# A change to a kernel

A Trainium2 kernel in Tile. Each change is traced through the code before it is run; then its result is given, and at the end why.

## The inputs

From the reference program:

~~~python
D_MODEL = 1024
BATCH = 1
SEQ = 1024
DEPTH = 1
CTX_LEN = 256
GRID_W = 64
D_CONV = 1024
CONV_W = 3
N_HEADS = 8
DK = 64
DV = 128
D_MLSTM = N_HEADS * DV
D_FF = 4 * D_MODEL
CHUNK = 128
N_DIR = 2
N_BRANCH = 2
EPS = 1e-6
STATE_SPLITS = (N_HEADS * DK, D_MLSTM, N_DIR * N_HEADS, N_DIR * N_HEADS)
REST_SPLITS = (N_HEADS * DK, D_MLSTM, D_CONV, D_CONV, D_CONV, N_BRANCH * D_MODEL)
COL_SPLITS = STATE_SPLITS + REST_SPLITS
D_IN = sum(COL_SPLITS)
N_STATE_COLS = sum(STATE_SPLITS)
COL_OFFSETS = tuple(np.cumsum(COL_SPLITS)[:-1].tolist())
STATE_OFFSETS = tuple(np.cumsum(STATE_SPLITS)[:-1].tolist())
F_GATE_OFFSET = N_HEADS * DK + D_MLSTM + N_DIR * N_HEADS
kernel_name = "hybrid_conv_mlstm_prefix_dit"
_drawn_inputs = setup_inputs
def setup_inputs(seed: int = 0) -> dict:
    key = jax.random.key(seed)
    ks = jax.random.split(key, 20)
    def nrm(k, shape, s):
        return jax.random.normal(k, shape, jnp.float32) * s
    b_in = nrm(ks[7], (DEPTH, D_IN), 0.02)
    b_in = b_in.at[:, F_GATE_OFFSET:F_GATE_OFFSET + N_DIR * N_HEADS].add(
        jnp.tile(jnp.linspace(3.0, 6.0, N_HEADS), N_DIR))
    return {
        "x": nrm(ks[0], (BATCH, SEQ, D_MODEL), 1.0),
        "c": nrm(ks[1], (BATCH, D_MODEL), 1.0),
        "ctx": nrm(ks[2], (BATCH, CTX_LEN, D_MODEL), 1.0),
        "c_ctx": nrm(ks[3], (D_MODEL,), 1.0),
        "w_mod": nrm(ks[4], (DEPTH, D_MODEL, 6 * D_MODEL), 0.5 * D_MODEL ** -0.5),
        "b_mod": nrm(ks[5], (DEPTH, 6 * D_MODEL), 0.02),
        "norm1_w": 1.0 + nrm(ks[6], (DEPTH, D_MODEL), 0.02),
        "w_in": nrm(ks[8], (DEPTH, D_MODEL, D_IN), D_MODEL ** -0.5),
        "b_in": b_in,
        "conv_w": nrm(ks[9], (DEPTH, CONV_W, D_CONV), 0.5),
        "mlstm_norm_w": 1.0 + nrm(ks[10], (DEPTH, D_MLSTM), 0.02),
        "w_conv_out": nrm(ks[11], (DEPTH, D_CONV, D_MODEL), D_CONV ** -0.5),
        "w_mlstm_out": nrm(ks[12], (DEPTH, D_MLSTM, D_MODEL), D_MLSTM ** -0.5),
        "w_out": nrm(ks[13], (DEPTH, D_MODEL, D_MODEL), D_MODEL ** -0.5),
        "norm2_w": 1.0 + nrm(ks[14], (DEPTH, D_MODEL), 0.02),
        "w_ff1": nrm(ks[15], (DEPTH, D_MODEL, D_FF), D_MODEL ** -0.5),
        "w_ff2": nrm(ks[16], (DEPTH, D_FF, D_MODEL), D_FF ** -0.5),
        "final_norm_w": 1.0 + nrm(ks[17], (D_MODEL,), 0.02),
    }
def setup_inputs(seed=0):
    import zlib
    import numpy as np
    out = dict(_drawn_inputs(seed))
    spreads = {}
    factors = {'ctx': 24.792,
     'c_ctx': 27.344,
     'norm1_w': 6.798,
     'mlstm_norm_w': 64.0,
     'norm2_w': 48.784,
     'final_norm_w': 8.045,
     'w_mlstm_out': 3.082}
    for name, (base, spread) in spreads.items():
        noise = np.random.default_rng([zlib.crc32(name.encode()), seed]).standard_normal(out[name].shape)
        drawn = base * np.exp(spread * noise) if base else spread * noise
        out[name] = __import__('jax').numpy.asarray(drawn.astype(out[name].dtype))
    for name, factor in factors.items():
        out[name] = (out[name] * factor).astype(out[name].dtype)
    return out
~~~

## The kernel

This version passes the check below. Parts that the changes do not touch are left out, as marked.

~~~python
from contextlib import ExitStack
import concourse.bass as bass
import concourse.tile as tile
from concourse import mybir
from concourse._compat import with_exitstack
F32 = mybir.dt.float32
F32R = mybir.dt.float32r
AF = mybir.ActivationFunctionType
ALU = mybir.AluOpType
PSUM = bass.MemoryType.PSUM
P = 128
D = 1024
KT = 8
T = 1024
TT = 8
NCTX = 2
H = 8
NF = 32
EPS = 1e-6
NPG = 37
NPG2 = 4
PUMP = 1300.0
F32N = (1, 2, 3, 4, 5, 8)
LO_G = (1, 4, 5, 6, 9, 11, 12, 15)
ORDER = (
# ... lines 26 to 32 left out
MOD_RATE = 0.16
YC = 448
U_K, U_Q, U_O, U_X, U_GC, U_GB, U_MA, U_MB = 0, 4, 8, 16, 24, 32, 40, 48
NUNIT = 56
COLS = {}
# ... lines 38 to 41 left out
NCOL = _off
CST = {}
# ... lines 44 to 49 left out
NCST = _off
@with_exitstack
def tile_block(ctx: ExitStack, tc: tile.TileContext, x, cx, w_mod1, w_mod, w_v0, w_v, w_unit, w_conv, w_mls, w_o, w_f1, w_f2, cols_d, rows_d, cst_d, out):
# ... lines 53 to 55 left out
        def __init__(self, e):
            self.e = e
        def __getattr__(self, name):
            f = getattr(self.e, name)
            def call(*a, **kw):
                i = f(*a, **kw)
                if pinned[0]:
                    tc.keep_in_program_order(i)
                return i
            return call
    V, A, G, PE, SY = Engine(nc.vector), Engine(nc.scalar), Engine(nc.gpsimd), Engine(nc.tensor), nc.sync
    cpool = ctx.enter_context(tc.tile_pool(name="cpool", bufs=1))
    dpool = ctx.enter_context(tc.tile_pool(name="dpool", bufs=1, space=bass.MemoryType.DRAM))
    pg = ctx.enter_context(tc.tile_pool(name="pg", bufs=NPG))
    ws = ctx.enter_context(tc.tile_pool(name="ws", bufs=2))
    def store(dst, src):
        nc.gpsimd.dma_start(dst, src)
    def dma(dst, src, pin=True):
        i = SY.dma_start(dst, src)
        if pin:
            tc.keep_in_program_order(i)
    uid = [0]
    def nm(s):
        uid[0] += 1
        return f"{s}_{uid[0]}"
    def page(shape, dt=F32, name="pg"):
        return pg.tile(shape, dt, tag="pg", name=nm(name))
    def half(name):
        return ws.tile([P, 512], F32, tag="half", name=nm(name), bufs=4)
    cols = cpool.tile([P, NCOL], F32, name="cols")
    cst0 = cpool.tile([P, NCST0], F32, name="cst0")
    cst1 = page([P, NCST - NCST0], name="cst1")
    def col(name, i=0, n=1):
        o = COLS[name][0] + i
        return cols[:, o : o + n]
    def C(name):
        o, n = CST[name]
        if o < NCST0:
            return cst0[:, o : o + n]
        return cst1[:, o - NCST0 : o - NCST0 + n]
    ident, flip = C("ident"), C("flip")
    mask = C("mask").rearrange("p (d t) -> p d t", d=2)
    def split(src, hi, lo, eng_hi=None, eng_lo=None, pin=False):
        p, pinned[0] = pinned[0], pinned[0] or pin
        V.tensor_copy(hi, src) if eng_hi is V else A.activation(hi, src, AF.Copy)
        (eng_lo or G).tensor_tensor(lo, src, hi.bitcast(F32), op=ALU.subtract)
        pinned[0] = p
    def load_w_now(src, eng_lo=None, eng_hi=None):
        n = 1024
        st = ws.tile([P, n], F32, tag="wst", name=nm("wst"))
        dma(st, src, pin=False)
        hi = ws.tile([P, n], F32R, tag="whi", name=nm("whi"))
        lo = ws.tile([P, n], F32R, tag="wlo", name=nm("wlo"))
        split(st, hi, lo, eng_hi, eng_lo)
        return hi, lo
    stream, ready = [], []
    def fetch(n=1):
        while stream and len(ready) < n:
            ready.append(load_w_now(*stream.pop(0)))
    def take():
        fetch(1)
        w = ready.pop(0)
        fetch(1)
        return w
    pumps = []
    credit = [0.0]
    def pump_one():
        while pumps:
            try:
                next(pumps[0])
                return
            except StopIteration:
                pumps.pop(0)
    def pump(ns):
        credit[0] += ns
        while credit[0] >= PUMP:
            credit[0] -= PUMP
            pump_one()
    def keep(f):
        def call(*a, **kw):
            p, pinned[0] = pinned[0], True
            f(*a, **kw)
            pinned[0] = p
        return call
    def drain():
        while pumps:
            pump_one()
    dma(cols, cols_d)
    ps_es = ExitStack()
    wm = ps_es.enter_context(tc.tile_pool(name="wm", bufs=2))
    psg = ctx.enter_context(tc.tile_pool(name="psg", bufs=3, space=PSUM))
    psm = ps_es.enter_context(tc.tile_pool(name="psm", bufs=1, space=PSUM))
    psg2, turn = [], [0]
    def bank(tag="g"):
        if tag == "g":
            pool = psg
            if psg2:
                pool = (psg, psg2[0])[turn[0] % 8 > 2]
                turn[0] += 1
            return pool.tile([P, 512], F32, tag="g", name=nm("psg"))
        return psm.tile([P, 512], F32, tag=tag, name=nm("ps" + tag), bufs=2 if tag == "o" else 1)
    sig = cpool.tile([P, 16], F32, name="sig")
    A.activation(sig, col("c2", 0, 16), AF.Sigmoid)
    sil = cpool.tile([P, 8, 2], F32, name="sil")
    V.tensor_tensor(sil, col("c2", 0, 16).rearrange("p (v k) -> p k v", v=2), sig.rearrange("p (v k) -> p k v", v=2), op=ALU.mult)
    silr = cpool.tile([P, 8, 4], F32R, name="silr")
    V.tensor_copy(silr[:, :, 0:2], sil)
    V.tensor_tensor(silr[:, :, 2:4], sil, silr[:, :, 0:2].bitcast(F32), op=ALU.subtract)
    sil4 = cpool.tile([P, 8, 4], F32, name="sil4")
    V.memset(sil4, 0.0)
    V.tensor_copy(sil4[:, :, 0:2], sil)
    eps_c = cpool.tile([P, 1], F32, name="eps_c")
# ... lines 168 to 170 left out
    def wide(st, eng_hi=None, eng_lo=None):
        hi, lo = page([P, 1024], F32R, "whi"), page([P, 1024], F32R, "wlo")
        split(st, hi, lo, eng_hi, eng_lo, pin=True)
        return hi, lo
    def load_wide(src, **kw):
        st = page([P, 1024], name="wst")
        dma(st, src)
        return wide(st, **kw)
    def load_wide_s(src, **kw):
        st = ws.tile([P, 1024], F32, tag="wst", name=nm("wst"))
        dma(st, src)
        return wide(st, **kw)
    dma(cst0, cst_d[:, :NCST0])
    def rstd_of(xt, scratch):
        ss = ws.tile([P, 1], F32, tag="ss", name=nm("ss"))
        keep(A.activation)(scratch, xt, AF.Square, accum_out=ss)
        sd = ws.tile([P, 1], F32, tag="sd", name=nm("sd"))
        A.activation(sd, ss, AF.Sqrt, bias=eps_c, scale=1.0 / D)
        rs = ws.tile([P, 1], F32, tag="rs", name=nm("rs"))
        V.reciprocal(rs, sd)
        return rs
    def transposed(tiles, k):
        b = bank(("m0", "o", "m1", "o")[k % 4])
        for j, t in enumerate(tiles):
            PE.transpose(b[:, j * P : (j + 1) * P], xs[t][:, k * P : (k + 1) * P], ident)
        return b[:, : len(tiles) * P]
    comb = ws.tile([4, 2], F32, tag="comb", name="comb", bufs=1)
# ... lines 198 to 200 left out
    mod1 = cpool.tile([P, 2, 2, 8], F32, name="mod1")
    bmod1 = col("bmod", 0, 16).rearrange("p (s k) -> p s k", s=2)
    def mod_load(n):
        w = page([P, 1024], name="wmod")
        dma(w, w_mod1[n // 2, n % 2])
        if n in F32N:
            return [(sil4, w)]
        hi, lo = [page([P, 1024], F32R, t_) if n % 2 else ws.tile([P, 1024], F32R, tag=t_, name=nm(t_)) for t_ in ("whi", "wlo")]
        A.activation(hi, w, AF.Copy)
        lows["o", n] = lambda: (G if n in LO_G else V).tensor_tensor(lo, w, hi.bitcast(F32), op=ALU.subtract)
        return [(silr, hi), (silr, lo)]
    def mod_rows(k):
        b = bank("o")[0:4, 0:256]
        for n in (2 * k, 2 * k + 1):
            ops = loads.pop(n)
            for j in range(4):
                for i, (a, w_) in enumerate(ops):
                    PE.matmul(b, a[:, 4 * (n % 2) + j, :], w_[:, j * 256 : j * 256 + 256], start=n % 2 == 0 and j == 0 and i == 0, stop=n % 2 == 1 and j == 3 and i == len(ops) - 1)
        return b
    def mod_cols(k, r):
        for s_ in range(2):
            PE.matmul(mcol[:, 4 * k + 2 * s_ : 4 * k + 2 * s_ + 2], r[:, s_ * P : (s_ + 1) * P], comb, start=True, stop=True)
        V.tensor_tensor(mod1[:, :, :, k], mcol[:, 4 * k : 4 * k + 4].rearrange("p (s v) -> p v s", s=2), bmod1[:, :, k][:, None, :].to_broadcast([P, 2, 2]), op=ALU.add)
        V.tensor_scalar(mod1[:, :, 1, k], mod1[:, :, 1, k], 1.0, col("n1", k), op0=ALU.add, op1=ALU.mult)
    hh_ = [page([P, T], F32R, "hh") for _ in range(KT)]
    hl_ = [page([P, T], F32R, "hl") for _ in range(KT)]
    def modulate(src, hi, sh, sc, i, keep=None):
        tmp = keep if keep is not None else half("mtmp")[:, : src.free_size()]
        if i % 2 and keep is None:
            A.activation(tmp, src, AF.Identity, bias=sh, scale=sc)
        else:
            V.tensor_scalar(tmp, src, sc, sh, op0=ALU.mult, op1=ALU.add)
        if hi is not None:
            A.activation(hi, tmp, AF.Copy)
        return tmp
    def modulate_split(src, hi, lo, sh, sc, i, keep=None):
        tmp = modulate(src, hi, sh, sc, i, keep)
        if hi is not None:
            (G if i % 2 else V).tensor_tensor(lo, tmp, hi.bitcast(F32), op=ALU.subtract)
    def cs_(k):
        return slice((k % 4) * 256, (k % 4) * 256 + 256)
    PASS = ((0, 0), (0, 1), (1, 0))
    def gemm_unit(w, act, rate=1.0):
        o = [bank(), bank()]
        for hf in range(2):
            for k in range(KT):
                for i, (a, b) in enumerate(PASS):
                    PE.matmul(o[hf], w[a][:, k * P : (k + 1) * P], act[b][k][:, hf * 512 : hf * 512 + 512], start=k == 0 and i == 0, stop=k == KT - 1 and i == 2)
                pump(650 * rate)
        return o
    hT = (hh_, hl_)
    def gemm_k(w, act, hf, o, k):
        for i, (a, b) in enumerate(PASS):
            for w_, o_ in zip(w, o):
                PE.matmul(o_, w_[a][:, k * P : (k + 1) * P], act[b][k][:, hf * 512 : hf * 512 + 512], start=k == 0 and i == 0, stop=k == KT - 1 and i == 2)
    def gemm_half(w, act, hf, o):
        for k in range(KT):
            gemm_k(w, act, hf, o, k)
    kb8 = cpool.tile([P, 4], F32, name="kb8")
    V.tensor_scalar(kb8, col("unit_b", U_K, 4), 0.125, None, op0=ALU.mult)
    def evac_k(p, kT, o, hf):
        A.activation(kT[:, hf * 512 : hf * 512 + 512], o, AF.Identity, bias=kb8[:, p : p + 1], scale=0.125)
    def evac_q(p, q2, o, hf):
        for hh in range(2):
            for dd in range(2):
                A.activation(
                    q2[hf][dd * 64 : dd * 64 + 64, hh, :], o[hh * 64 : hh * 64 + 64, :],
                    AF.Identity, bias=col("unit_b", U_Q + p)[hh * 64 : hh * 64 + 64, :],
                )
# ... lines 270 to 280 left out
    gb = wm.tile([P, 32], F32, name="gb", bufs=1)
    dma(gb, rows_d[0:1, 1024:1056].to_broadcast([P, 32]))
    gz = wm.tile([P, 2, 160], F32, tag="e", name="gz", bufs=3)
    def v_out(p):
        vb = wm.tile([P, 256], F32, tag="vb", name=nm("vb"), bufs=1)
        dma(vb, rows_d[0:1, p * 256 : p * 256 + 256].to_broadcast([P, 256]), pin=p == 0)
        va = [page([P, 2, 4, 129], name="va") for _ in range(2)]
        vc = wm.tile([P, 2, 2, 129], F32, tag="vc", name=nm("vc"), bufs=1)
        for t_ in (*va, vc):
            G.memset(t_[:, :, :, 128:129], 1.0)
        return va, vc, vb
    def load_v0(i):
        kn = min(3, KT - 3 * i)
        st = ws.tile([P, 1024], F32, tag="wst", name=nm("v0s"))[:, :864].rearrange("p (k n) -> p k n", n=288)
        dma(st[:, :kn, :], w_v0[:, 3 * i : 3 * i + kn, :])
        hi, lo = [ws.tile([P, 3, 288], F32R, tag=t_, name=nm(t_)) if i < 2 else page([P, 3, 288], F32R, t_) for t_ in ("whi", "wlo")]
        A.activation(hi[:, :kn, :], st[:, :kn, :], AF.Copy)
        lows["b", i] = lambda: V.tensor_tensor(lo[:, :kn, :], st[:, :kn, :], hi[:, :kn, :].bitcast(F32), op=ALU.subtract)
        return [(hi[:, k, :], lo[:, k, :]) for k in range(kn)]
    def begin_v(p):
        wts = []
        fetch(2)
        for _ in range(2):
            hi, lo = [w.rearrange("p (k n) -> p k n", n=256) for w in ready.pop(0)]
            wts += [(hi[:, k, :], lo[:, k, :]) for k in range(4)]
            fetch(1)
        return *v_out(p), wts, 256
    def chunk_v(p, c, vs):
        _, _, _, wts, n = vs
        o = bank()
        for k in range(KT):
# ... lines 312 to 316 left out
            for i, (a, b) in enumerate(((0, 0), (0, 1), (1, 0))):
                PE.matmul(o[:, :n], acts[a], wts[k][b], start=k == 0 and i == 0, stop=k == KT - 1 and i == 2)
            if k % 4 == 3:
                pump(1300)
        return o
    def chunk_out(p, c, vs, o):
        va, vc, vb, _, _ = vs
        dst = va[c // 4][:, :, c % 4, 0:128] if c < 8 else vc[:, :, c - 8, 0:128]
        V.tensor_tensor(dst, o[:, 0:256].rearrange("p (h v) -> p h v", h=2), vb.rearrange("p (h v) -> p h v", h=2), op=ALU.add)
        if p == 0:
            for i in range(2):
                gd_ = (gz[:, i, 0:128].rearrange("p (d c h) -> p d c h", d=2, c=8)[:, :, c] if c < 8 else gz[:, i, 128:160].rearrange("p (d c h) -> p d c h", d=2, c=2)[:, :, c - 8])
                s_ = slice(i * 16, i * 16 + 16)
                V.tensor_tensor(gd_, o[:, 256 + i * 16 : 272 + i * 16].rearrange("p (d h) -> p d h", d=2), gb[:, s_].rearrange("p (d h) -> p d h", d=2), op=ALU.add)
    def proj_v(p):
        vs = begin_v(p)
        for c in (8, 9, 0, 1, 2, 3, 4, 5, 6, 7):
            chunk_out(p, c, vs, chunk_v(p, c, vs))
            if c == 5:
                fetch(1)
        return vs[:2]
    def proj_k(p):
# ... lines 339 to 346 left out
        for k in range(KT):
            for i, (a, b) in enumerate(PASS):
                PE.matmul(o[:, :256], w[a][:, k * P : (k + 1) * P], (hch, hcl)[b][k // 4][:, cs_(k)], start=k == 0 and i == 0, stop=k == KT - 1 and i == 2)
        pump(2600)
        A.activation(kcT, o[:, :256], AF.Identity, bias=kb8[:, p : p + 1], scale=0.125)
        return kT, kcT
    def proj_q(p):
        q2 = [page([P, 2, 512], name="q2") for _ in range(2)]
        o = gemm_unit(take(), hT)
        for hf in range(2):
            evac_q(p, q2, o[hf], hf)
        return q2
    gt = {n_: cpool.tile([P, 160 if n_ == "a" else 128], F32, name="gt_" + n_) for n_ in ("a", "wk", "gd")}
    ga = gt["a"]
    gv = {n_: t_[:, 0:128].rearrange("p (d c h) -> p d c h", d=2, c=8) for n_, t_ in gt.items()}
    wkc = cpool.tile([P, 2, 2, 8], F32, name="wkc")
    md = cpool.tile([P, 8, 8], F32, name="md")
    hsT = [None] * H
    nmd = dpool.tile([2, P, P], F32, name="nmd")
    nmv = nmd.rearrange("i (d c h) t -> i d c h t", d=2, c=8)
    def gates():
        IF = cst1[:, 0:256]
# ... lines 369 to 372 left out
        def small(n):
            i = next(i for i in range(3) if used[i] + n <= 1024)
            used[i] += n
            return sm[i][:, used[i] - n : used[i]]
# ... lines 377 to 417 left out
        at = small(128)
# ... lines 419 to 474 left out
    wqz = [wm.tile([P, 2, 2, 128], F32, name=f"wqz{i}", bufs=1) for i in range(2)]
    for t_ in wqz:
        G.memset(t_, 0.0)
    def mlstm(p, va, vc, kT, kcT, q2):
        h0 = 2 * p
        cs = [page([P, 2, 4, 129], name="cs") for _ in range(2)]
        def C_(t, c):
            return t[c // 4][:, :, c % 4, :]
        def weighted_k(src, wk):
            kt_ = bank("u")
            PE.transpose(kt_[:, 0:128], src, ident)
            kw = wm.tile([P, 2, 2, 64], F32, tag="kw", name=nm("kw"))
            V.tensor_tensor(
                kw, kt_[:, 0:128].rearrange("p (h k) -> p h k", h=2)[:, :, None, :].to_broadcast([P, 2, 2, 64]),
                wk.rearrange("p d h -> p h d")[:, :, :, None].to_broadcast([P, 2, 2, 64]), op=ALU.mult)
            return kw.rearrange("p h d k -> p h (d k)")
# ... lines 491 to 509 left out
        def prep(c):
            e = wm.tile([P, 2, 2, 128], F32, tag="e", name=nm("e"), bufs=3)
            dma(e, nmv[0, :, c, h0 : h0 + 2, :].unsqueeze(0).to_broadcast([P, 2, 2, 128]), pin=False)
            w = wm.tile([P, 2, 128], F32, tag="w", name=nm("w"))
# ... lines 514 to 524 left out
        def scores(c, e):
            sd = []
            for hh in range(2):
                lo_ = slice(hh * 64, hh * 64 + 64)
                mt = bank(("m0", "m1")[hh])
                PE.matmul(mt[:, 0:128], kT[lo_, c * P : (c + 1) * P], q2[c // 4][lo_, hh, (c % 4) * P : (c % 4) * P + P], start=True, stop=True)
                sdt = wm.tile([P, 2, 128], F32, tag="sdt", name=nm("sdt"), bufs=3)
                keep(V.tensor_tensor)(sdt, mt[:, None, 0:128].to_broadcast([P, 2, 128]), e[:, :, hh], op=ALU.mult)
                sd.append(sdt)
            return sd
# ... lines 535 to 545 left out
        ssq = wm.tile([P, 2, 8], F32, tag="ssq", name=nm("ssq"), bufs=2)
        for c in range(8):
# ... lines 548 to 561 left out
            for hh in range(2):
                o2 = ots[hh][:, 0:258].rearrange("p (d v) -> p d v", d=2)
                dn = wm.tile([P, 2], F32, tag="dn", name=nm("dn"))
                V.tensor_tensor(dn, o2[:, :, 128], gv["gd"][:, :, c, h0 + hh], op=ALU.max)
                V.scalar_tensor_tensor(dn, o2[:, :, 128], -1.0, dn, op0=ALU.mult, op1=ALU.max)
                rcp = wm.tile([P, 2], F32, tag="rcp", name=nm("rcp"))
# ... lines 568 to 571 left out
                sq = wm.tile([P, 128], F32, tag="sq", name=nm("sq"), bufs=1)
# ... lines 573 to 594 left out
    TILES = (range(4), range(4, 8), range(8, 10))
    def feat(g, k):
        v, sl = (0, slice(g * 512, g * 512 + 512)) if g < 2 else (1, cs_(k))
        hi, lo = (hh_[k], hl_[k]) if g < 2 else (hch[k // 4], hcl[k // 4])
        return hi[:, sl], lo[:, sl], mod1[:, v, 0, k : k + 1], mod1[:, v, 1, k : k + 1]
    def load(t):
        xs[t] = page([P, D], name="x")
        dma(xs[t], x[t * P : (t + 1) * P, :] if t < 8 else cx[(t - 8) * P : (t - 7) * P, :])
    def square(t):
        xh = page([P, D], name="xh")
        ss = ws.tile([P, 1], F32, tag="ss", name=nm("ss"))
        A.activation(xh, xs[t], AF.Square, accum_out=ss)
        sd = ws.tile([P, 1], F32, tag="sd", name=nm("sd"))
        A.activation(sd, ss, AF.Sqrt, bias=eps_c, scale=1.0 / D)
        made["h", t] = xh, sd
    def hat(t):
        xh, sd = made.pop(("h", t))
        rs = ws.tile([P, 1], F32, tag="rs", name=nm("rs"))
        V.reciprocal(rs, sd)
        V.tensor_scalar(xh, xs[t], rs, None, op0=ALU.mult)
        xs[t] = xh
    def item(i):
# ... lines 617 to 647 left out
        elif op == "w":
            st = ws.tile([P, 1024], F32, tag="wst", name=nm("wst"))
# ... lines 650 to 681 left out
    def evac2(o, f):
        for hf in range(2):
            f(o[hf], slice(hf * 512, hf * 512 + 512))
# ... lines 685 to 690 left out
        def f(b, s):
            sg = half("sg")
            A.activation(sg, b, AF.Sigmoid, bias=col("unit_b", U_O + h))
            V.tensor_tensor(sg, sg, hsT[h][:, s], op=ALU.mult)
            split(sg, hi[:, s], lo[:, s], eng_lo=V)
# ... lines 696 to 701 left out
    B = (Bh, Bl)
    ps_es.close()
    psg2.append(ctx.enter_context(tc.tile_pool(name="psg2", bufs=5, space=PSUM)))
    pg2 = ctx.enter_context(tc.tile_pool(name="pg2", bufs=NPG2))
    def page2(shape, dt=F32, name="pg2"):
        return pg2.tile(shape, dt, tag="pg2", name=nm(name))
    def gated(mu, act, n, f, rate=0.0):
        om = gemm_unit(take(), hT, rate)
        sg = [half("sg") for _ in range(2)]
        for hf in range(2):
            A.activation(sg[hf], om[hf], AF.Sigmoid, bias=col("unit_b", mu + n))
        oy = gemm_unit(take(), act, rate)
        for hf in range(2):
            f(oy[hf], sg[hf], slice(hf * 512, hf * 512 + 512))
    m2 = cpool.tile([P, 4, 8], F32, name="m2")
    ones_r = pg2.tile([P, P], F32R, tag="ones", name="ones_r", bufs=1)
    V.tensor_copy(ones_r, C("ones"))
    def mod_rest():
        for s in range(4):
            acc = page([P, D], name="macc")
            for k in range(KT):
                st = pg2.tile([P, D], F32, tag="mst", name=nm("mst"), bufs=1)
# ... lines 724 to 743 left out
    def grow(s, bs=None):
        g = page([P, D], name="grow")
        for hf in range(2):
            b = bs[hf] if bs else bank()
            for k in range(4):
                PE.transpose(b[:, k * P : (k + 1) * P], m2[:, s, 4 * hf + k : 4 * hf + k + 1].to_broadcast([P, P]), ident)
            A.copy(g[:, hf * 512 : hf * 512 + 512], b)
        return g
# ... lines 752 to 758 left out
    def split_a():
        hi, lo = page([P, T], F32R, "Ah"), page([P, T], F32R, "Al")
        split(Af.pop(0), hi, lo)
        Ah.append(hi)
        Al.append(lo)
# ... lines 764 to 784 left out
        def f(b, sg, s):
            V.tensor_tensor(sg, b, sg, op=ALU.mult)
            G.tensor_tensor(t2[n][:, s], t2[n][:, s], sg, op=ALU.add)
        gated(U_MA, (Ah, Al), n, f)
    Mp = {}
    for hf in range(2):
        for n in range(KT):
            if n % 2 == 0:
                Mp[hf, n // 2] = page([P, 2, 512], F32R, "Mh"), page([P, 2, 512], F32R, "Ml")
            hi, lo = Mp[hf, n // 2]
            split(t2[n][:, hf * 512 : hf * 512 + 512], hi[:, n % 2], lo[:, n % 2], eng_lo=V if n % 2 else G)
    g1 = grow(0)
    x1 = [None] * TT
    x1s = dpool.tile([TT, P, D], F32, name="x1s")
    f0 = [page([P, 2, 512], name="f0") for _ in range(4)]
    f1 = []
    ops = {}
    def feat2(fs, k):
        return fs[k // 2][:, k % 2, :]
    def part(i, k):
        return ops[i, k]
    def operand(i, src, later=False, **kw):
        todo = []
        for k in range(0, 4, 2):
            hi, lo = page([P, 2, 512], F32R, "oh"), page([P, 2, 512], F32R, "ol")
            for j in range(2):
                ops[i, k + j] = hi[:, j, :], lo[:, j, :]
                todo.append(lambda k=k, j=j: split(src(k + j), *part(i, k + j), eng_lo=V, **({n: e[j] for n, e in kw.items()})))
                if not later:
                    todo.pop(0)()
        return todo
    def out_proj(tg, hf, besides=()):
        s_ = slice(hf * 512, hf * 512 + 512)
        bs = [bank() for _ in range(4)]
        for q in range(4):
            w = take()
            for kk in range(2):
                k = 2 * q + kk
                for j, b in enumerate(bs):
                    t = 4 * tg + j
                    for i, (a_, w_) in enumerate(PASS):
                        PE.matmul(b, Mp[tg, k // 2][a_][:, k % 2, j * P : (j + 1) * P], w[w_][:, kk * 512 : kk * 512 + 512], start=k == 0 and i == 0, stop=k == KT - 1 and i == 2)
            if besides:
                besides[q]()
        for j, b in enumerate(bs):
            t = 4 * tg + j
            tmp = half("otmp")
            keep(V.tensor_tensor)(tmp, b, g1[:, s_], op=ALU.mult)
            (G if j % 2 else V).tensor_tensor(x1[t][:, s_], x1[t][:, s_], tmp, op=ALU.add)
    def norm2(tg):
        hats = []
        for t in range(4 * tg, 4 * tg + 4):
            xh = page([P, D], name="xh")
            rs = rstd_of(x1[t], xh)
            V.tensor_scalar(xh, x1[t], rs, None, op0=ALU.mult)
            hats.append(xh)
            store(x1s[t], x1[t])
        return hats
    def h2_feature(hats, fs, k, b, e=None):
        for j, xh in enumerate(hats):
            PE.transpose(b[:, j * P : (j + 1) * P], xh[:, k * P : (k + 1) * P], ident)
        sh, sc = m2[:, 1, k : k + 1], m2[:, 2, k : k + 1]
        if k >= 4 or e is A:
            A.activation(feat2(fs, k), b, AF.Identity, bias=sh, scale=sc)
        else:
            V.tensor_scalar(feat2(fs, k), b, sc, sh, op0=ALU.mult, op1=ALU.add)
    def load_x1(tg):
        for t in range(4 * tg, 4 * tg + 4):
            x1[t] = page2([P, D], name="x1") if t < NPG2 else page([P, D], name="x1")
            dma(x1[t], x[t * P : (t + 1) * P, :])
    NP = NF // 2
    EARLY = 3
    fq = [dpool.tile([NP, P, n], F32, name=f"fq{i}") for i, n in enumerate((512, 1024, 1024, 1024))]
    raw, aw = {}, {}
    homes = {}
    def home(n_, i, n, make, dt=F32, shape=(P, 1024)):
        if (n_, i % n) not in homes:
            homes[n_, i % n] = make(list(shape), dt, n_)
        return homes[n_, i % n]
    def in_ws(shape, dt, name):
        return ws.tile(shape, dt, tag=name, name=nm(name))
    def in_mst(shape, dt, name):
        return pg2.tile(shape, dt, tag="mst", name=nm(name), bufs=1)
    def load_row(p, n, own=False):
        if p >= EARLY:
            st = home("wst" if p % 2 else "wst2", n >= NP, 2, (lambda s_, d_, n_: in_ws(s_, d_, "wst")) if p % 2 else page)
        else:
            st = page([P, 1024], name="wst") if own else in_ws([P, 1024], F32, "wst")
        dma(st, w_f1[n], pin=False)
        raw.setdefault(p, []).append(st)
    def load_pair(p):
        for n in (p, p + NP):
            load_row(p, n)
    L, R = slice(0, 512), slice(512, 1024)
    def first_row(p):
        hi, lo = [home(t_, p, 2, in_ws, F32R) if p >= EARLY else page([P, 1024], F32R, t_) for t_ in ("whi", "wlo")]
        split(raw[p][0], hi, lo, eng_lo=V)
        aw[p, "a"] = hi, lo
    def sums(p):
        a, c = raw.pop(p)
        V.tensor_tensor(a[:, L], a[:, L], c[:, L], op=ALU.subtract)
        V.tensor_tensor(c[:, L], c[:, L], c[:, R], op=ALU.add)
        V.tensor_tensor(c[:, R], c[:, R], a[:, L], op=ALU.subtract)
        V.tensor_tensor(a[:, R], a[:, R], c[:, R], op=ALU.subtract)
        aw[p, "f"] = c, a
    def second_block(p):
        c = raw[p][1]
        t = home("a22", p, 2, page, F32R, (P, 2, 512)) if p else page([P, 2, 512], F32R, "a22")
        split(c[:, R], t[:, 0], t[:, 1], eng_lo=V)
        aw[p, "d"] = t[:, 0], t[:, 1]
    def sums_row(p, i):
        n_ = ("s12", "s34")[i]
        if p == 1:
            hi, lo = in_ws([P, 1024], F32R, "whi"), in_ws([P, 1024], F32R, "wlo")
        else:
            hi, lo = [home(t_, i, 2, page2, F32R) for t_ in ("sh", "sl")]
        split(aw[p, "f"][i], hi, lo, eng_lo=V)
        aw[p, n_] = hi, lo
    def second_row(p):
        for i in range(2):
            sums_row(p, i)
    FACTOR = {1: ("a", 0, "B11"), 2: ("a", 4, "B21"), 3: ("s34", 4, "B22"), 4: ("d", 0, "T4"), 5: ("s12", 0, "T1"), 6: ("s12", 4, "T2"), 7: ("s34", 0, "T3")}
    def product(p, m, o, more=False, last=True):
        n_, k0, b_ = FACTOR[m]
        w = aw[p, n_]
        for k in range(4):
            act = part(b_, k)
            for i, (a, b) in enumerate(PASS):
                keep(PE.matmul)(o, w[a][:, (k0 + k) * P : (k0 + k + 1) * P], act[b], start=not more and k == 0 and i == 0, stop=last and k == 3 and i == 2, skip_group_check=True)
    load_x1(0)
    out_proj(0, 0)
    load_x1(1)
    out_proj(0, 1)
    for n in (0, NP):
        load_row(0, n, own=True)
    hats = norm2(0)
    out_proj(1, 0, (lambda: first_row(0), lambda: load_row(1, 1, own=True), lambda: second_block(0), lambda: (sums(0), second_row(0))))
    for k in range(KT):
        h2_feature(hats, f0, k, bank())
    load_row(1, 1 + NP, own=True)
    load_row(2, 2, own=True)
    out_proj(1, 1, (
        lambda: (first_row(1), second_block(1)),
        lambda: operand("B11", lambda k: feat2(f0, k), eng_hi=(A, V)),
        lambda: (first_row(2), raw.pop(2), sums(1)),
        lambda: operand("B21", lambda k: feat2(f0, 4 + k), eng_hi=(A, V)),
    ))
    pinned[0] = True
    hats = norm2(1)
    fb = [bank() for _ in range(8)]
    fturn = [0]
    def fbank():
        fturn[0] += 1
        return fb[(fturn[0] - 1) % 8]
    us, xb, wb, fc, fd, after = {}, {}, {}, {}, {}, {}
    def m1(p):
        xb[p] = fbank()
        product(p, 1, xb[p])
        us[p] = half("u2")
        A.copy(us[p], xb[p])
    def m2_(p):
        product(p, 2, xb[p], more=True)
        fc[p] = home("fc", p, 2, page) if p >= EARLY else page([P, 1024], name="fc")
        A.activation(fc[p][:, L], xb.pop(p), AF.Relu)
    def m6(p):
        y = fbank()
        product(p, 6, y)
        V.tensor_tensor(us[p], y, us[p], op=ALU.add)
    def m7(p):
        wb[p] = fbank()
        product(p, 7, wb[p])
    def m5(p):
        z, c = fbank(), fc[p]
        product(p, 5, z)
        fd[p] = home("fd", 0, 1, page) if p >= EARLY - 1 else page([P, 1024], name="fd")
        V.tensor_tensor(c[:, R], z, us[p], op=ALU.add)
        V.tensor_tensor(fd[p][:, R], wb[p], c[:, R], op=ALU.add)
    def m3(p):
        v, c = fbank(), fc[p]
        product(p, 3, v)
        V.tensor_tensor(c[:, R], v, c[:, R], op=ALU.add)
        A.activation(c[:, R], c[:, R], AF.Relu)
        A.activation(c, c, AF.Square)
        store(fq[0][p], c[:, L])
    def m4(p):
        w_, c, d = wb.pop(p), fc.pop(p), fd.pop(p)
        product(p, 4, w_, more=True)
        after[p] = w_, c, d
    def end_d(p):
        w_, c, d = after[p]
        V.tensor_tensor(d[:, L], w_, us.pop(p), op=ALU.add)
        A.activation(d, d, AF.Relu)
        A.activation(d, d, AF.Square)
        store(fq[1][p], d)
    def end_f(p):
        _, c, d = after.pop(p)
        g_, h_ = home("f12", 0, 1, page), home("f34", 0, 1, in_mst)
        V.tensor_tensor(g_[:, L], c[:, R], d[:, R], op=ALU.add)
        V.tensor_tensor(g_[:, R], g_[:, L], c[:, L], op=ALU.subtract)
        store(fq[2][p], g_)
        V.tensor_tensor(h_[:, L], c[:, L], c[:, R], op=ALU.subtract)
        V.tensor_tensor(h_[:, R], d[:, L], g_[:, R], op=ALU.subtract)
        store(fq[3][p], h_)
    for p in range(EARLY):
        m1(p)
    m2_(0)
    f1 += [page([P, 2, 512], name="f1") for _ in range(4)]
    t2f = [page([P, 2, 512], name="t2f") for _ in range(2)]
    b12, b22, t1, t4, t2_ = (lambda k: feat2(f1, k)), (lambda k: feat2(f1, 4 + k)), (lambda k: feat2(f0, k)), (lambda k: feat2(f0, 4 + k)), (lambda k: feat2(t2f, k))
    parts_ = operand("T2", t2_, later=True)
    for k in range(4):
        for j in (k, 4 + k):
            h2_feature(hats, f1, j, fb[EARLY + (2 * k + j // 4) % (8 - EARLY)], A)
        V.tensor_tensor(t1(k), b12(k), t1(k), op=ALU.subtract)
        V.tensor_tensor(t2_(k), b22(k), t1(k), op=ALU.subtract)
        if k:
            parts_.pop(0)()
    parts_.pop(0)()
    load_row(2, 2)
    load_row(2, 2 + NP)
    m2_(1)
    m2_(2)
    sums_row(1, 0)
    for k in range(4):
        V.tensor_tensor(b12(k), b22(k), b12(k), op=ALU.subtract)
    operand("T3", b12)
    m6(0)
    sums_row(1, 1)
    m6(1)
    m7(0)
    operand("T1", t1)
    m7(1)
    operand("B22", b22)
    m5(0)
    for k in range(4):
        V.tensor_tensor(t4(k), t4(k), t2_(k), op=ALU.subtract)
    m5(1)
    operand("T4", t4)
    second_block(2)
    sums(2)
    m3(0)
    sums_row(2, 0)
    sums_row(2, 1)
    load_pair(3)
    m3(1)
    m4(0)
    end_d(0)
    end_f(0)
    m4(1)
    X, Y = fb[0:4], fb[4:8]
    SRC = {1: (0, 0), 2: (1, 0), 4: (1, 1), 5: (2, 0), 6: (2, 1), 7: (3, 0), 3: (3, 1)}
    wq = {}
    def quarter(q, k, dst=None):
        if dst is None:
            if k % 2 == 0:
                wq[q, k // 2] = page([P, 2, 512], name="wq")
            dst = wq[q, k // 2][:, k % 2, :]
        r = (k + NP * (q // 2)) * P
        dma(dst, w_f2[r : r + P, (q % 2) * 512 : (q % 2) * 512 + 512])
    def wblock(q, k):
        return wq[q, k // 2][:, k % 2, :]
    def ring(n_, i, dt, n=4):
        return home("2" + n_, i, n, lambda s_, d_, _: (in_ws if i % n < 2 else page)(s_, d_, n_), dt)
    steps = [(m, k) for m in (1, 5, 2, 6, 7, 3, 4) for k in range(NP)]
    sums2, made2 = {}, {}
    def gather(i):
        m, k = steps[i]
        st = ring("wst", i, F32, 6)
        t_, h_ = SRC[m]
        dma(st[:, L], fq[t_][k][:, h_ * 512 : h_ * 512 + 512])
        b = st[:, R]
        if m == 1:
            quarter(0, k)
            b = wblock(0, k)
        elif m == 5:
            quarter(1, k, b)
            V.tensor_tensor(wblock(0, k), b, wblock(0, k), op=ALU.subtract)
            b = wblock(0, k)
        elif m == 2:
            quarter(2, k, b)
        elif m == 6:
            quarter(3, k)
            V.tensor_tensor(wblock(0, k), wblock(3, k), wblock(0, k), op=ALU.subtract)
            b = wblock(0, k)
        elif m == 7:
            quarter(1, k, b)
            V.tensor_tensor(b, wblock(3, k), b, op=ALU.subtract)
        elif m == 3:
            b = wblock(3, k)
        else:
            quarter(2, k, b)
            V.tensor_tensor(b, b, wblock(0, k), op=ALU.subtract)
        sums2[i] = st, b
    def prepare(i):
        m, k = steps[i]
        st, b = sums2.pop(i)
        hi, lo = ring("whi", i, F32R), ring("wlo", i, F32R)
        if m in (2, 7, 4):
            split(st, hi, lo, eng_lo=V)
        else:
            split(st[:, L], hi[:, L], lo[:, L], eng_lo=V)
            split(b, hi[:, R], lo[:, R], eng_lo=V)
        made2[i] = hi, lo
    def step(i, ts, o, more):
        m, k = steps[i]
        ab = made2[i]
        for j in ts:
            for n_, (a, b) in enumerate(PASS):
                keep(PE.matmul)(o[j], ab[a][:, j * P : (j + 1) * P], ab[b][:, R], start=not more and k == 0 and n_ == 0, stop=k == NP - 1 and n_ == 2, skip_group_check=True)
    CUT = 288
    last_banks = Y[2][:, :CUT], Y[3][:, : 512 - CUT]
    def last_tile(i, c):
        m, k = steps[i]
        ab = made2[i]
        cols_ = slice(512, 512 + CUT) if c == 0 else slice(512 + CUT, 1024)
        for n_, (a, b) in enumerate(PASS):
            keep(PE.matmul)(last_banks[c], ab[a][:, 3 * P : 4 * P], ab[b][:, cols_], start=k == 0 and n_ == 0, stop=k == NP - 1 and n_ == 2, skip_group_check=True)
    AHEAD = 3
    def four(name):
        t = [page2([P, 2, 512], name=name) for _ in range(2)]
        return [t[j // 2][:, j % 2, :] for j in range(4)]
    def gated_sum(t, s, o, u=None):
        tmp = []
        def first():
            tmp.append(half("ftmp"))
            V.tensor_tensor(tmp[0], o, u if u is not None else g2[:, s], op=ALU.add if u is not None else ALU.mult)
        steps_ = [first]
        if u is not None:
            steps_.append(lambda: V.tensor_tensor(tmp[0], tmp[0], g2[:, s], op=ALU.mult))
        steps_.append(lambda: V.tensor_tensor(x1[t][:, s], x1[t][:, s], tmp[0], op=ALU.add))
        return steps_
    def load_rows(ts):
        for t in ts:
            x1[t] = page([P, D], name="x1")
            dma(x1[t], x1s[t])
    def finish(t):
        y = page([P, D], name="y")
        rs = rstd_of(x1[t], y)
        V.scalar_tensor_tensor(y, x1[t], rs, fw, op0=ALU.mult, op1=ALU.mult)
        store(out[t * P : (t + 1) * P, :], y)
    for p in range(2, NP):
        n = p + 1 if p + 1 < NP else None
        if n and n + 1 < NP:
            load_pair(n + 1)
        if p < EARLY:
            first_row(n)
            second_block(n)
        end_d(p - 1)
        if p >= EARLY:
            m1(p)
            end_f(p - 1)
        m6(p)
        if n and p >= EARLY:
            first_row(n)
            second_block(n)
        if p >= EARLY:
            m2_(p)
        if n:
            sums(n)
            if p < EARLY:
                end_f(p - 1)
        else:
            for i in range(AHEAD):
                gather(i)
                prepare(i)
            gather(AHEAD)
        m7(p)
        m5(p)
        if n:
            sums_row(n, 0)
        m3(p)
        if n:
            sums_row(n, 1)
        m4(p)
    end_d(NP - 1)
    LAST = 4
    tail = len(steps) - LAST
    later = []
    for i in range(tail):
        m, k = steps[i]
        if i + AHEAD + 1 < len(steps):
            gather(i + AHEAD + 1)
        prepare(i + AHEAD)
        o = Y if m in (5, 6, 3) else X
        if m == 4:
            step(i, range(3), o, True)
            for c in range(2):
                last_tile(i, c)
        else:
            step(i, range(4), o, m == 2)
        if i == 1:
            end_f(NP - 1)
            ua, ub = four("ua"), four("ub")
        if i == 3:
            g2 = grow(3, Y[0:2])
            fw = page([P, D], name="fw")
            dma(fw, rows_d[0:1, 1056:2080].to_broadcast([P, D]))
        if m == 2 and k == 0:
            load_rows(range(4))
        if m == 6 and k == 8:
            load_rows(range(4, 8))
        for _ in range(2 if m == 3 else 1):
            if later:
                later.pop(0)()
        if k == NP - 1:
            assert not later
            if m == 1:
                for j in range(4):
                    A.copy(ua[j], X[j])
            elif m == 5:
                later += [lambda j=j: V.tensor_tensor(ub[j], Y[j], ua[j], op=ALU.add) for j in range(4)]
            elif m == 2:
                for j in range(4):
                    later += gated_sum(j, L, X[j])
            elif m == 6:
                later += [lambda u=u, j=j: V.tensor_tensor(u[j], Y[j], u[j], op=ALU.add) for j in range(4) for u in (ua, ub)]
            elif m == 7:
                for j in range(4):
                    later += gated_sum(4 + j, R, X[j], ub[j])
                later += gated_sum(7, L, X[3], ua[3])
                for j in range(3):
                    later += gated_sum(4 + j, L, ua[j])
            elif m == 3:
                a, b, c, d = [gated_sum(j, R, Y[j], ub[j]) for j in (2, 3, 0, 1)]
                a.pop(0)()
                b.pop(0)()
                later += a + b + c + d
    prepare(len(steps) - 1)
    for f in later:
        f()
    for j in range(4):
        t = 4 + j
        cuts = (0, 512) if j < 3 else (0, CUT, 512)
        n = len(cuts)
        y, xf = page([P, D], name="y"), page([P, D], name="xf")
        ss = ws.tile([P, 4], F32, tag="ss4", name=nm("ss4"))
        A.activation(y[:, R], x1[t][:, R], AF.Square, accum_out=ss[:, 0:1])
        V.tensor_scalar(ss[:, 0:1], ss[:, 0:1], 1.0 / D, EPS, op0=ALU.mult, op1=ALU.add)
        G.tensor_tensor(xf[:, R], x1[t][:, R], fw[:, R], op=ALU.mult)
        for c in range(1, n):
            s = slice(cuts[c - 1], cuts[c])
            w = cuts[c] - cuts[c - 1]
            for i in range(tail, len(steps)):
                if j < 3:
                    step(i, (j,), X, True)
                else:
                    last_tile(i, c - 1)
            tmp = half("ftmp")[:, :w]
            V.tensor_tensor(tmp, X[j] if j < 3 else last_banks[c - 1], g2[:, s], op=ALU.mult)
            V.tensor_tensor(x1[t][:, s], x1[t][:, s], tmp, op=ALU.add)
            A.activation(y[:, s], x1[t][:, s], AF.Square, accum_out=ss[:, c : c + 1])
            if c + 1 < n:
                V.tensor_scalar(ss[:, c : c + 1], ss[:, c : c + 1], 1.0 / D, ss[:, c - 1 : c], op0=ALU.mult, op1=ALU.add)
            V.tensor_tensor(xf[:, s], x1[t][:, s], fw[:, s], op=ALU.mult)
        for t_ in ((0, 1), (2,), (3,), ())[j]:
            finish(t_)
        rs = ws.tile([P, 2], F32, tag="rs2", name=nm("rs2"))
        A.activation(rs[:, 0:1], ss[:, n - 1 : n], AF.Sqrt, bias=ss[:, n - 2 : n - 1], scale=1.0 / D)
        V.reciprocal(rs[:, 1:2], rs[:, 0:1])
        yc = YC if t == TT - 1 else D
        A.activation(y[:, :yc], xf[:, :yc], AF.Copy, scale=rs[:, 1:2])
        if yc < D:
            V.tensor_scalar(y[:, yc:], xf[:, yc:], rs[:, 1:2], None, op0=ALU.mult)
        dma(out[t * P : (t + 1) * P, :], y, pin=False)
def _layout(i):
    import numpy as np
    def units(w):
        k, n = w.shape
        return np.ascontiguousarray(w.reshape(KT, P, n // P, P).transpose(2, 1, 0, 3).reshape(n // P, P, KT * P))
    def colv(v):
        return v.reshape(-1, P).T
    w_in, b_in = i["w_in"][0], i["b_in"][0]
    o = {}
    o["x"] = i["x"][0]
    o["cx"] = i["ctx"][0]
    wm_ = i["w_mod"][0]
    o["w_mod1"] = wm_[:, : 2 * D].reshape(2, 4, P, 2, KT, P).transpose(4, 0, 2, 1, 3, 5).reshape(KT, 2, P, 1024)
    o["w_mod"] = wm_[:, 2 * D :]
    wv = w_in[:, 512:1536]
    v0 = np.concatenate([wv[:, 0:256], w_in[:, 1536:1568]], axis=1)
    o["w_v0"] = v0.reshape(KT, P, 288).transpose(1, 0, 2)
    o["w_v"] = wv[:, 256:].reshape(KT, P, 3, 256).transpose(2, 1, 0, 3).reshape(3, P, KT * 256)
    reg = [(0, 512), (1568, 512), (2080, 1024), (3104, 1024), (4128, 1024), (5152, 1024), (6176, 2048)]
    o["w_unit"] = units(np.concatenate([w_in[:, s : s + n] for s, n in reg], axis=1))
    o["w_conv"] = units(i["w_conv_out"][0])
    o["w_mls"] = units(i["w_mlstm_out"][0])
    o["w_o"] = i["w_out"][0].reshape(4, 2, P, 2, 512).transpose(3, 0, 2, 1, 4).reshape(2, 4, P, 1024)
    o["w_f1"] = units(i["w_ff1"][0])
    o["w_f2"] = i["w_ff2"][0]
    bm = i["b_mod"][0].reshape(6, D)
    parts = {
        "unit_b": colv(np.concatenate([b_in[s : s + n] for s, n in reg])),
        "n1": colv(i["norm1_w"][0]), "n2": colv(i["norm2_w"][0]), "mn": colv(i["mlstm_norm_w"][0]),
        "cw": colv(i["conv_w"][0].reshape(-1)),
        "bmod": colv(bm.reshape(-1)),
        "c2": np.concatenate([colv(i["c"][0]), colv(i["c_ctx"])], axis=1),
    }
    o["cols"] = np.concatenate([parts[n] for n in COLS], axis=1)
    o["rows"] = np.concatenate([b_in[512:1568], i["final_norm_w"]])[None, :]
    r = np.arange(P)
    eye = np.eye(P)
    d_, c_, h_ = r // 64, (r // 8) % 8, r % 8
    j_ = np.where(d_ == 0, c_, 7 - c_)
    s, t = r[:, None], r[None, :]
    dh = np.arange(16)
    rc = np.arange(32)
    def rows128(a):
        return np.concatenate([a, np.zeros((P - a.shape[0], a.shape[1]))], axis=0)
    sel = (d_ * 8 + h_)[:, None] == dh[None, :]
    selc = ((rc // 16) * 8 + rc % 8)[:, None] == dh[None, :]
    comb = np.zeros((P, 2))
    comb[[0, 2], 0] = 1
    comb[[1, 3], 1] = 1
    cst = {
        "ident": eye, "ident2": eye, "flip": eye[::-1], "dsel": (d_[:, None] == d_[None, :]) * 1.0,
        "t2": (r[:, None] % 64 == np.arange(64)[None, :]) * 1.0,
        "tri": np.concatenate([s <= t, s >= t], axis=1) * 1.0,
        "e": (j_[:, None] == np.arange(8)[None, :]) * 1.0,
        "sel": sel * 1.0, "selt": rows128(sel.T * 1.0), "selc": rows128(selc * 1.0), "selct": rows128(selc.T * 1.0),
        "ec": rows128(((rc // 8) % 2)[:, None] == np.arange(2)[None, :]),
        "mask": np.concatenate([np.where(s <= t, 0.0, -3e38), np.where(s >= t, 0.0, -3e38)], axis=1),
        "comb": comb, "ones": np.ones((P, P)),
    }
    o["cst"] = np.concatenate([cst[n] for n in CST], axis=1).astype(np.float32)
    return {k: np.ascontiguousarray(v) for k, v in o.items()}
def kernel(**inputs):
    import numpy as _np
    import concourse.bacc as _bacc
    import concourse.tile as _tile
    from concourse import mybir as _mybir
    from concourse.bass_utils import run_bass_kernel_spmd as _run
    nc = _bacc.Bacc("TRN2", target_bir_lowering=False, num_devices=1)
    arrays, args = {}, []
    for name, a in _layout({k: _np.asarray(v) for k, v in inputs.items()}).items():
        arrays[f"in_{name}_dram"] = a
        args.append(nc.dram_tensor(f"in_{name}_dram", a.shape, _mybir.dt.from_np(a.dtype), kind="ExternalInput").ap())
    args.append(nc.dram_tensor("out_0_dram", (T, D), F32, kind="ExternalOutput").ap())
    with _tile.TileContext(nc) as tc:
        tile_block(tc, *args)
    r = _run(nc, [arrays], core_ids=[0])
    return r.results[0]["out_0_dram"].reshape(1, T, D)
~~~

## The check

Each version is built for the chip and then run in the instruction-level simulator with its race detector on. The run must end, and the outputs must be finite and agree with the reference within bounds. A version can fail by a data race, a semaphore race, a deadlock, NaN or inf, wrong values, a read of memory that it has not written, or a refusal by the build. The simulator fills memory that was never written with NaN and refuses most reads of bytes that still belong to an earlier tile. Tile gives a tile its slot at its first write; tiles of one tag take their slots in the order in which the code first writes them, while other ready work may be reordered; a deadlock over slots is found when the kernel is built. The race detector takes semaphore waits and drains, with what follows from them, as order. Queue order serves between TensorE's matmuls and transposes, except in the row-tile case below; on another engine it does not order a compute instruction's write after an earlier compute instruction's read, whatever the distance. It also counts as data races, when nothing orders them, two engines on one PSUM bank and 32-partition quadrant, reads included; two matmuls from different row tiles of one tiling mode into one bank and quadrant; and two Pool instructions in which different Q7 cores both read or both write the same 16 partitions, the cores being counted from each operand's start partition. A wait on an engine's compute instruction covers its earlier compute instructions. Most reads of SBUF or PSUM bytes last written under another tensor's name are refused, padding included.

## Change 1, to the kernel above

~~~diff
--- before.py
+++ after.py
@@ -987,7 +987,6 @@
         store(fq[3][p], h_)
     for p in range(EARLY):
         m1(p)
-    m2_(0)
     f1 += [page([P, 2, 512], name="f1") for _ in range(4)]
     t2f = [page([P, 2, 512], name="t2f") for _ in range(2)]
     b12, b22, t1, t4, t2_ = (lambda k: feat2(f1, k)), (lambda k: feat2(f1, 4 + k)), (lambda k: feat2(f0, k)), (lambda k: feat2(f0, 4 + k)), (lambda k: feat2(t2f, k))
@@ -1002,12 +1001,13 @@
     parts_.pop(0)()
     load_row(2, 2)
     load_row(2, 2 + NP)
-    m2_(1)
-    m2_(2)
     sums_row(1, 0)
     for k in range(4):
         V.tensor_tensor(b12(k), b22(k), b12(k), op=ALU.subtract)
+    m2_(0)
+    m2_(1)
     operand("T3", b12)
+    m2_(2)
     m6(0)
     sums_row(1, 1)
     m6(1)
@@ -1022,14 +1022,13 @@
     operand("T4", t4)
     second_block(2)
     sums(2)
+    sums_row(2, 0)
     m3(0)
-    sums_row(2, 0)
     sums_row(2, 1)
     load_pair(3)
     m3(1)
     m4(0)
     end_d(0)
-    end_f(0)
     m4(1)
     X, Y = fb[0:4], fb[4:8]
     SRC = {1: (0, 0), 2: (1, 0), 4: (1, 1), 5: (2, 0), 6: (2, 1), 7: (3, 0), 3: (3, 1)}
@@ -1124,8 +1123,6 @@
         store(out[t * P : (t + 1) * P, :], y)
     for p in range(2, NP):
         n = p + 1 if p + 1 < NP else None
-        if n and n + 1 < NP:
-            load_pair(n + 1)
         if p < EARLY:
             first_row(n)
             second_block(n)
@@ -1134,6 +1131,10 @@
             m1(p)
             end_f(p - 1)
         m6(p)
+        if p < EARLY:
+            end_f(p - 2)
+        if n and n + 1 < NP:
+            load_pair(n + 1)
         if n and p >= EARLY:
             first_row(n)
             second_block(n)
~~~

### Trace

1. Hunks in order.
   - `m2_(0)` leaves its place before `f1`. It touches bank `xb[0]`, page `fc[0]` and `aw[0,"a"]`.
   - `m2_(1)` and `m2_(2)` leave their place before `sums_row(1, 0)`. `m2_(0)` and `m2_(1)` now precede `operand("T3", b12)`, and `m2_(2)` follows it.
   - `sums_row(2, 0)` moves before `m3(0)`; it writes homes `sh`,0 and `sl`,0.
   - `end_f(0)` moves from before `m4(1)` into the loop at p=2, after `m6(2)`. It touches `f12`, `f34`, `fq[2][0]` and `fq[3][0]`.
   - `load_pair(n + 1)` moves from the head of the loop body to after `m6(p)`.

2. Banks. `m1(0..2)` take fb[0], fb[1] and fb[2]. Does anything hit them before the delayed `m2_`? The transposes use `fb[EARLY + (2 * k + j // 4) % (8 - EARLY)]`, which is fb[3] to fb[7]. `m2_` never calls `fbank()`, so the turn is unchanged: m6(0) fb[3], m6(1) fb[4], m7(0) fb[5], m7(1) fb[6], m5(0) fb[7], m5(1) fb[0], m3(0) fb[1], m3(1) fb[2]. Bank 0 is reused only after `m2_(0)`'s Relu in program order.

3. Accumulation. `product(p, 2, xb[p], more=True)` has no start. The Trainium skill states that a start clears the bits of its own bank and quadrants only, and that engine reads leave them alone. No start falls in fb[0..2] between m1 and m2_, so the sum still adds to m1's result. `us[p]` is copied from m1 alone, earlier in the code.

4. Operands of `m2_`. Could B21 or `a` be stale? `operand("B21", ...)` split f0[4..7] into its own pages before the loop rewrites f0's first half, and t4 is rewritten much later. `aw[0..2,"a"]` are own pages, since `first_row` uses `page` for p < EARLY. All stay valid.

5. Pages, NPG=37. Live after `norm2(1)`, once `Mp`, g1 and x1[4..7] have gone: f0 4, a(0..2) 6, a22 2, raw[1] 2, B11 4, B21 4, hats 4, which is 26. `cst1` needs at most one more if it is still live. Previously fc[0] came and two `a` pages went before f1. Now f1 4, t2f 2 and T2 4 make 36 without any release. The second T2 pair is first written at k=3, after the hats' last transposes, so hats can already be released. Does this close a cycle? No: 36 fits, and even 37 does.

6. Next: hats gone, 32; m2_(0) 33 then 31; m2_(1) 32 then 30; T3 34, then 32 as b12 goes; m2_(2) 33 then 31; sums_row(1,1) releases raw[1], 29. T1 reaches at most 33, then 31; B22 at most 35, then 33; fd[0] 34; t2f goes, 32; fd[1] 33; T4 peaks at 37 at most and settles at 35; second_block(2) 36.

7. With `end_f(0)` delayed: m4(0) releases the first a22, 35; m4(1) the next, 34. In the loop at p=2, second_block(3) makes 35. `end_f(0)` adds f12, 36, and releases fc[0] and fd[0], 34. load_pair(4) adds two `wst2` pages, 36. end_f(1) returns to 34, and m5(2)'s `fd` home makes 35. Had load_pair(4) stayed ahead of end_f(0), the count would have been tight; here it follows.

8. `sums_row(2, 0)` overwrites s12 of p=0. Its readers are m6(0) and m5(0), both earlier. m3(0) reads s34, which `sums_row(2, 1)` overwrites only afterwards. Its source c is finished by `sums(2)`.

9. `end_f(0)`: does the data survive? `after.pop(0)` finds the entry m4(0) left. fc[0] and fd[0] are separate pages, as `fd` uses a home only from p=2 and `fc` from p=3. `end_d(0)` squared d before. `if p < EARLY` holds only for p=2, so it runs once, before end_f(1) reuses f12 and f34; Tile orders that reuse against the stores. `gather` reads fq much later.

10. `load_pair(n + 1)`. At p=2 `first_row(3)` uses raw[3], loaded before the loop. At p=3 pair 5 reuses the home of pair 3, last read by `sums_row(3, 1)` in trip 2. At p=13 pair 15 is loaded and consumed in trip 14; at p=14 n+1=16 is skipped. No read precedes its load.

11. Half tag, bufs=4: m1(0..2) hold three; m1(3) comes after us[0] and us[1] are finished in end_d. No pool there gains demand.

12. Forecast: a pass. The riskiest new access is the allocation of f1, t2f and T2 with no `a` page yet released; the count of 36 against `NPG = 37`, with hats released before the last T2 pair, closes it. Undisplayed lines could hold another long-lived page, which leaves a small chance of a slot deadlock.

Verdict before the run: it passes the check (chance of passing: 89 in 100).

### Result

The version passed the check.

## Why change 1 passed

A near version deadlocked:

~~~text
DeadlockException: Deadlock detected!
Tile f12_1649_9991 (needed by I-9993, InstTensorTensor from kernel.py::61) is waiting for a slot of tag 'pg' of pool 'pg' (bufs=37); all of that tag's slots are held by a22_1557_9416, a22_1642_9889, fc_1619_9723, fc_1624_9749, fc_1625_9763, fd_1636_9855, fd_1637_9874, oh_1561_9449, oh_1563_9455, oh_1570_9523, oh_1572_9529, oh_1611_9639, oh_1613_9641, oh_1620_9725, oh_1622_9731, oh_1628_9807, oh_1630_9813, oh_1632_9831, oh_1634_9837, oh_1638_9877, oh_1640_9883, ol_1562_9450, ol_1564_9456, ol_1571_9524, ol_1573_9530, ol_1612_9640, ol_1614_9642, ol_1621_9726, ol_1623_9732, ol_1629_9808, ol_1631_9 [cut]
[cut]
~~~

From that version to this one:

~~~diff
--- before.py
+++ after.py
@@ -1006,6 +1006,6 @@
         V.tensor_tensor(b12(k), b22(k), b12(k), op=ALU.subtract)
     m2_(0)
+    m2_(1)
     operand("T3", b12)
-    m2_(1)
     m2_(2)
     m6(0)
@@ -1124,6 +1124,4 @@
     for p in range(2, NP):
         n = p + 1 if p + 1 < NP else None
-        if n and n + 1 < NP:
-            load_pair(n + 1)
         if p < EARLY:
             first_row(n)
@@ -1136,4 +1134,6 @@
         if p < EARLY:
             end_f(p - 2)
+        if n and n + 1 < NP:
+            load_pair(n + 1)
         if n and p >= EARLY:
             first_row(n)
~~~

The weak place is tag `pg` with `NPG = 37` where `end_f(0)` enters the loop. Just before it 35 slots are taken: seven operand sets of four pages (28), three `fc`, two `fd`, and two `a22` homes. `fc[0]` and `fd[0]` have their last readers inside `end_f(0)`, so they cannot leave before its `f12` page has a slot.

Here `end_f(p - 2)` stands before `load_pair(n + 1)`. `f12` is the 36th page, the release of two gives 34, and the two `wst2` pages of pair 4 give 36.

The near version ran `load_pair(n + 1)` at the head of the body. For p=2 that takes two `wst2` pages first: 35 + 2 = 37. `f12` then finds every slot held, and the pages it would free wait behind it. The message says this: `f12_1649_9991` waits, with `a22`, `fc`, `fd` and the `oh`/`ol` pages as holders. Its list is cut, so the two `wst2` pages are likely, by count. The deciding rule, from the check, is that tiles of one tag take slots in the code's write order.

On a chip. No chip run of this version is shown, and a pass in the simulator leaves that open.

The trace in hindsight. The forecast was right. Step 7 decided it by placing `f12` before `load_pair(4)`.

Step 7, "m4(1) the next, 34": false. Block 1's `a22` is `home("a22", p, 2, ...)` and stays for block 3, so 35 remain. "second_block(3) makes 35": false. It reuses that home and adds none. The two errors cancel.

Step 7, "the count would have been tight": false. 35 + 2 + 1 = 38 against 37, a deadlock.

Step 6, "sums_row(1,1) releases raw[1]": it releases one page; the other is last read in `sums_row(1, 0)`. The counts from `m2_(0)` to `m2_(2)` are therefore one too high; the total of 29 still holds.

Step 12 ranked `f1`, `t2f` and T2 as riskiest; the near run failed at `f12`. The result settles the slot doubt about undisplayed lines.

To carry over. When a step that frees pages is delayed past new loads on the same tag, count the slots at its own first write, treating reused homes as held. The pages that it frees cannot pay for the one it needs first if their last readers wait behind that first write.
